# Feed-forward up stage: the seven-product chunks widened from 4..20 to 3..21, with the work around them rearranged across SP, Pool, ACT, DVE and PE, and idle products added in the pooling layer

A Trainium2 kernel in raw Bass, reviewed for correctness before it was run.

## The reference

~~~python
import math
import jax, jax.numpy as jnp
from jax import lax
import numpy as np
D_MODEL = 1024
BATCH = 1
SEQ = 512
DEPTH = 4
N_MIXERS = 3
N_ATTN_LAYERS = (DEPTH + 2) // 3
N_CONV_LAYERS = (DEPTH + 1) // 3
N_POOL_LAYERS = DEPTH // 3
N_HEADS = 8
HEAD_DIM = D_MODEL // N_HEADS // 2
ROT_DIM = HEAD_DIM // 4
ROPE_THETA = 500000.0
Q_BLOCK = 128
LAMBDA_STD = 0.1
CONV_WIDTH = 31
POOL_WINDOWS = (2, 4, 8, 16)
N_POOL_GROUPS = len(POOL_WINDOWS)
POOL_GROUP = D_MODEL // N_POOL_GROUPS
D_FF = int(math.ceil(8 * D_MODEL / 3 / 256) * 256)
ALPHA = float((2 * DEPTH) ** 0.25)
BETA = float((8 * DEPTH) ** -0.25)
LN_EPS = 1e-5
kernel_name = 'hybrid_diffattn_conformer_pool_deepnorm'
def _layer_norm(x, g, b):
    x32 = x.astype(jnp.float32)
    mu = jnp.mean(x32, axis=-1, keepdims=True)
    var = jnp.mean(jnp.square(x32 - mu), axis=-1, keepdims=True)
    y = (x32 - mu) * lax.rsqrt(var + LN_EPS) * g.astype(jnp.float32) + b.astype(jnp.float32)
    return y.astype(x.dtype)
def _rms_norm(x, g):
    x32 = x.astype(jnp.float32)
    y = x32 * lax.rsqrt(jnp.mean(jnp.square(x32), axis=-1, keepdims=True) + LN_EPS) * g.astype(jnp.float32)
    return y.astype(x.dtype)
def _rope_tables(seq, dtype):
    inv_freq = ROPE_THETA ** (-jnp.arange(0, ROT_DIM, 2, dtype=jnp.float32) / ROT_DIM)
    pos = jnp.arange(seq, dtype=jnp.float32)
    ang = pos[:, None] * inv_freq[None, :]
    return jnp.cos(ang).astype(dtype), jnp.sin(ang).astype(dtype)
def _partial_rope(x, cos, sin):
    half = ROT_DIM // 2
    c = cos[None, :, None, None, :]
    s = sin[None, :, None, None, :]
    x1 = x[..., :half]
    x2 = x[..., half:ROT_DIM]
    return jnp.concatenate([x1 * c - x2 * s, x2 * c + x1 * s, x[..., ROT_DIM:]], axis=-1)
def _diff_attention(x, wqkv, wo, lam, subln_g, cos, sin, lambda_init):
    B, S, _ = x.shape
    qkv = x @ wqkv
    q, k, v = jnp.split(qkv, 3, axis=-1)
    q = _partial_rope(q.reshape(B, S, N_HEADS, 2, HEAD_DIM), cos, sin)
    k = _partial_rope(k.reshape(B, S, N_HEADS, 2, HEAD_DIM), cos, sin)
    v = v.reshape(B, S, N_HEADS, 2 * HEAD_DIM)
    lam32 = lam.astype(jnp.float32)
    lam_full = (jnp.exp(jnp.sum(lam32[0] * lam32[1])) - jnp.exp(jnp.sum(lam32[2] * lam32[3]))
                + lambda_init)
    scale = HEAD_DIM ** -0.5
    n_blocks = S // Q_BLOCK
    q_blocks = q.reshape(B, n_blocks, Q_BLOCK, N_HEADS, 2, HEAD_DIM).transpose(1, 0, 2, 3, 4, 5)
    starts = jnp.arange(n_blocks, dtype=jnp.int32) * Q_BLOCK
    k_pos = jnp.arange(S, dtype=jnp.int32)
    def one_block(args):
        q_blk, start = args
        s = jnp.einsum('bqhmd,bkhmd->bhmqk', q_blk, k).astype(jnp.float32) * scale
        q_pos = start + jnp.arange(Q_BLOCK, dtype=jnp.int32)
        causal = k_pos[None, :] <= q_pos[:, None]
        s = jnp.where(causal, s, -1e30)
        p = jax.nn.softmax(s, axis=-1)
        a = p[:, :, 0] - lam_full * p[:, :, 1]
        return jnp.einsum('bhqk,bkhe->bqhe', a.astype(v.dtype), v)
    o = lax.map(one_block, (q_blocks, starts))
    o = o.transpose(1, 0, 2, 3, 4).reshape(B, S, N_HEADS, 2 * HEAD_DIM)
    o = _rms_norm(o, subln_g) * (1.0 - lambda_init)
    return o.reshape(B, S, N_HEADS * 2 * HEAD_DIM) @ wo
def _conformer_conv(x, pw1_w, pw1_b, dw_w, dw_b, ln_g, ln_b, pw2_w, pw2_b):
    h = x @ pw1_w + pw1_b
    a, gate = jnp.split(h, 2, axis=-1)
    h = a * jax.nn.sigmoid(gate)
    h = lax.conv_general_dilated(
        h, dw_w[:, None, :].astype(h.dtype), window_strides=(1,),
        padding=[(CONV_WIDTH - 1, 0)],
        dimension_numbers=('NWC', 'WIO', 'NWC'),
        feature_group_count=D_MODEL) + dw_b
    h = jax.nn.silu(_layer_norm(h, ln_g, ln_b))
    return h @ pw2_w + pw2_b
def _multiscale_pool(x, pool_w, pool_b, pool_scale):
    B, S, D = x.shape
    x32 = x.astype(jnp.float32)
    csum = jnp.concatenate([jnp.zeros((B, 1, D), jnp.float32), jnp.cumsum(x32, axis=1)], axis=1)
    t_idx = jnp.arange(S, dtype=jnp.int32)
    outs = []
    for g, w in enumerate(POOL_WINDOWS):
        cg = csum[..., g * POOL_GROUP:(g + 1) * POOL_GROUP]
        upper = cg[:, 1:]
        lower = jnp.concatenate([jnp.zeros((B, w - 1, POOL_GROUP), jnp.float32),
                                 cg[:, :S - w + 1]], axis=1)
        count = jnp.minimum(t_idx + 1, w).astype(jnp.float32)[None, :, None]
        outs.append((upper - lower) / count)
    pooled = (jnp.concatenate(outs, axis=-1) - x32).astype(x.dtype)
    y = jnp.einsum('bsgc,gcd->bsgd', pooled.reshape(B, S, N_POOL_GROUPS, POOL_GROUP), pool_w)
    return (y.reshape(B, S, D) + pool_b) * pool_scale
def _swiglu(x, w13, w2):
    h = x @ w13
    g, u = jnp.split(h, 2, axis=-1)
    return (jax.nn.silu(g) * u) @ w2
def setup_inputs(seed: int = 0) -> dict:
    key = jax.random.key(seed)
    ks = jax.random.split(key, 24)
    D = D_MODEL
    f32 = jnp.float32
    nrm = lambda k, shape, s: jax.random.normal(k, shape, f32) * s
    return {
        'x': nrm(ks[0], (BATCH, SEQ, D), 1.0),
        'attn_wqkv': nrm(ks[1], (N_ATTN_LAYERS, D, 3 * D), D ** -0.5),
        'attn_wo': nrm(ks[2], (N_ATTN_LAYERS, D, D), BETA * D ** -0.5),
        'attn_lambda': nrm(ks[3], (N_ATTN_LAYERS, 4, HEAD_DIM), LAMBDA_STD),
        'attn_subln_g': 1.0 + nrm(ks[4], (N_ATTN_LAYERS, 2 * HEAD_DIM), 0.02),
        'conv_pw1_w': nrm(ks[5], (N_CONV_LAYERS, D, 2 * D), D ** -0.5),
        'conv_pw1_b': nrm(ks[6], (N_CONV_LAYERS, 2 * D), 0.02),
        'conv_dw_w': nrm(ks[7], (N_CONV_LAYERS, CONV_WIDTH, D), CONV_WIDTH ** -0.5),
        'conv_dw_b': nrm(ks[8], (N_CONV_LAYERS, D), 0.02),
        'conv_ln_g': 1.0 + nrm(ks[9], (N_CONV_LAYERS, D), 0.02),
        'conv_ln_b': nrm(ks[10], (N_CONV_LAYERS, D), 0.02),
        'conv_pw2_w': nrm(ks[11], (N_CONV_LAYERS, D, D), BETA * D ** -0.5),
        'conv_pw2_b': nrm(ks[12], (N_CONV_LAYERS, D), 0.02),
        'pool_w': nrm(ks[13], (N_POOL_LAYERS, N_POOL_GROUPS, POOL_GROUP, POOL_GROUP), BETA * POOL_GROUP ** -0.5),
        'pool_b': nrm(ks[14], (N_POOL_LAYERS, D), 0.02),
        'pool_scale': 1.0 + nrm(ks[15], (N_POOL_LAYERS, D), 0.1),
        'ffn_w13': nrm(ks[16], (DEPTH, D, 2 * D_FF), D ** -0.5),
        'ffn_w2': nrm(ks[17], (DEPTH, D_FF, D), BETA * D_FF ** -0.5),
        'ln1_g': 1.0 + nrm(ks[18], (DEPTH, D), 0.02),
        'ln1_b': nrm(ks[19], (DEPTH, D), 0.02),
        'ln2_g': 1.0 + nrm(ks[20], (DEPTH, D), 0.02),
        'ln2_b': nrm(ks[21], (DEPTH, D), 0.02),
    }
def reference(x, attn_wqkv, attn_wo, attn_lambda, attn_subln_g,
              conv_pw1_w, conv_pw1_b, conv_dw_w, conv_dw_b, conv_ln_g, conv_ln_b,
              conv_pw2_w, conv_pw2_b, pool_w, pool_b, pool_scale,
              ffn_w13, ffn_w2, ln1_g, ln1_b, ln2_g, ln2_b):
    cos, sin = _rope_tables(x.shape[1], x.dtype)
    for i in range(DEPTH):
        mixer, j = i % N_MIXERS, i // N_MIXERS
        if mixer == 0:
            lambda_init = 0.8 - 0.6 * math.exp(-0.3 * i)
            h = _diff_attention(x, attn_wqkv[j], attn_wo[j], attn_lambda[j], attn_subln_g[j],
                                cos, sin, lambda_init)
        elif mixer == 1:
            h = _conformer_conv(x, conv_pw1_w[j], conv_pw1_b[j], conv_dw_w[j], conv_dw_b[j],
                                conv_ln_g[j], conv_ln_b[j], conv_pw2_w[j], conv_pw2_b[j])
        else:
            h = _multiscale_pool(x, pool_w[j], pool_b[j], pool_scale[j])
        x = _layer_norm(ALPHA * x + h, ln1_g[i], ln1_b[i])
        x = _layer_norm(ALPHA * x + _swiglu(x, ffn_w13[i], ffn_w2[i]), ln2_g[i], ln2_b[i])
    return x
_drawn_inputs = setup_inputs
def setup_inputs(seed=0):
    import zlib
    import numpy as np
    out = dict(_drawn_inputs(seed))
    spreads = {}
    factors = {'attn_lambda': 5.94,
     'attn_subln_g': 22.256,
     'conv_pw1_b': 8.0,
     'conv_dw_b': 8.0,
     'conv_ln_g': 24.937,
     'conv_ln_b': 23.495,
     'conv_pw2_b': 4.548,
     'pool_b': 4.57,
     'pool_scale': 3.584}
    for name, (base, spread) in spreads.items():
        noise = np.random.default_rng([zlib.crc32(name.encode()), seed]).standard_normal(out[name].shape)
        drawn = base * np.exp(spread * noise) if base else spread * noise
        out[name] = __import__('jax').numpy.asarray(drawn.astype(out[name].dtype))
    for name, factor in factors.items():
        out[name] = (out[name] * factor).astype(out[name].dtype)
    return out
~~~

## The kernel before

This version passed the check below.

Parts that the change does not touch are left out, as marked.

~~~python
import math
from contextlib import ExitStack
import numpy as np
import concourse.bass as bass
from concourse import mybir
D, SEQ, DEPTH = 1024, 512, 4
P = 128
KD = D // P
TB = SEQ // P
BANK = 512
HEADS, HD = 8, 64
ROT = HD // 4
CONV_W = 31
PAD = CONV_W - 1
WINDOWS = (2, 4, 8, 16)
DFF = int(math.ceil(8 * D / 3 / 256) * 256)
FC = DFF // P
ALPHA = float((2 * DEPTH) ** 0.25)
EPS = 1e-5
RING = 4
LEAD = 2
TAIL = 4
ORDER = (2, 3, 0, 1)
UNIT = 8 * P
IN_ORDER = (0, 1, 2, 3)
PE_TAPS = (10, 10, 10, 10, 10, 10, 10, 10)
DIAGS = 16
FREE_TAPS = 4
SEVEN_FROM, SEVEN_TO = 4, 20
SEVENS = SEVEN_TO - SEVEN_FROM
HALF = SEQ // 2
MIXER = ("attention", "convolution", "pooling")
UNITS = {"attention": (("v", KD), ("qk", 2 * HEADS), ("wo", KD)),
         "convolution": (("pw1", 2 * KD), ("pw2", KD)),
         "pooling": ()}
def lambda_init(i):
    return 0.8 - 0.6 * math.exp(-0.3 * i)
def tap_starts(stream):
    starts = [0]
    for c in range(stream, KD, 2):
        starts.append(starts[-1] + CONV_W - PE_TAPS[c])
    return starts
def order_of(n):
    around_pooling = n // 2 < DEPTH and (MIXER[n // 2 % 3] == "pooling" and n % 2 == 0
                                         or n % 2 == 1 and n // 2 + 1 < DEPTH and MIXER[(n // 2 + 1) % 3] == "pooling")
    return IN_ORDER if around_pooling else ORDER
def to_pooling(b):
    return b % 2 == 0 and 0 < b < 2 * DEPTH and MIXER[b // 2 % 3] == "pooling"
def turned_before(b):
    return sum(TB for k in range(b) if not to_pooling(k))
def first_units():
# ... lines 52 to 57 left out
AHEAD = 2
AHEAD_STAGES = ("v", "pw1", "up")
# ... lines 60 to 85 left out
FORM_NUMBER = {f: n + 1 for n, f in enumerate(form_order())}
FORMS = len(FORM_NUMBER)
G_A1, G_S1, G_S23, G_A22, G_S4 = range(5)
FORM_GROUP = {"A11": G_A1, "A12": G_A1, "S1": G_S1, "S2": G_S23, "S3": G_S23, "A22": G_A22, "S4": G_S4}
FORM_PLACE = {"A11": (0, 0), "A12": (0, 1), "S2": (1, 0), "S3": (1, 1), "A22": (2, 0), "S4": (2, 1), "S1": (3, 0)}
# ... lines 91 to 107 left out
C_IDENT, C_MASK, C_COS, C_SIN = 0, P, 2 * P, 2 * P + SEQ
C_ALL = C_SIN + SEQ
GROUPS = len(WINDOWS)
EDGE = max(WINDOWS)
B_FIRST, B_EDGE = GROUPS * P, 2 * GROUPS * P
B_ALL = B_EDGE + GROUPS * EDGE
def build(nc, x, wqkv, wo, lam, pw1, cln_g, cln_b, pw2, pw2_b, pool_w, pool_b, pool_s, w13, w2, g1, b1, g2, b2,
          columns, constants, bands, out):
    f32, f32r, bf16 = mybir.dt.float32, mybir.dt.float32r, mybir.dt.bfloat16
    ALU, ACT, AX = mybir.AluOpType, mybir.ActivationFunctionType, mybir.AxisListType
# ... lines 118 to 120 left out
    def sb(name, shape, dt=f32):
        return ctx.enter_context(nc.sbuf_tensor(name, shape, dt))
    def sem(name):
        return ctx.enter_context(nc.semaphore(name))
# ... lines 125 to 196 left out
    ps = ctx.enter_context(nc.psum_tensor("ps", [P, 8, BANK], f32))
    T_BANK, S_BANK = 3, 4
# ... lines 199 to 280 left out
    def _(sp):
        def load(u, src, i=None):
            r = u % RING
            step = 0 if i is None else i * RING
            if u >= RING:
                sp.wait_ge(w_hi_done, step + (u - RING + 1))
                sp.wait_ge(w_lo_done, step + (u - RING + 1))
            sp.dma_start(raw[:, r, :] if len(src.shape) == 2 else raw[:, r, :].rearrange("p (k n) -> p k n", n=src.shape[2]),
                         src).then_inc(raw_loaded[r], 16)
# ... lines 290 to 310 left out
        def load_up(i):
            u0 = unit0[i, "up"]
            for c in range(FC):
                for h in range(2):
                    u = u0 + 2 * c + h
                    src = by_columns(w13[i], h * DFF + c * P)
                    if SEVEN_FROM <= c - 2 < SEVEN_TO:
                        p = SEVENS * i + c - 2 - SEVEN_FROM
                        sp.wait_ge(form_lo[G_S4], p + 1)
                        sp.wait_ge(form_lo[G_S1], p + 1)
                        sp.dma_start(raw[:, u % RING, :].rearrange("p (k n) -> p k n", n=P), src).then_inc(raw_loaded[u % RING], 16)
                    else:
                        load(u, src)
        def load_x(t):
            sp.dma_start(x_nat[:, t, :], x[t * P:(t + 1) * P, :]).then_inc(x_loaded[t], 16)
        def load_v(i, c):
            load(unit0[i, "v"] + c, wqkv[i // 3, c * P:(c + 1) * P, 2 * D:3 * D])
        sp.dma_start(ident, constants[:, C_IDENT:C_IDENT + P]).then_inc(ident_loaded, 16)
        load_x(ORDER[0])
        load_x(ORDER[1])
# ... lines 331 to 334 left out
        for c in range(2, RING):
            load_v(0, c)
        sp.dma_start(cst[:, P:C_ALL], constants[:, P:C_ALL]).then_inc(cst_loaded, 16)
        for i in range(DEPTH):
            j = i // 3
            mixer = MIXER[i % 3]
            if mixer == "attention":
                for c in range(0 if i else RING, KD):
                    load_v(i, c)
                load_pairs(wqkv[j], unit0[i, "qk"], HEADS, 0, D)
                load_rows(wo[j], unit0[i, "wo"], KD)
            elif mixer == "convolution":
                load_pairs(pw1[j], unit0[i, "pw1"], KD, 0, D)
                load_rows(pw2[j], unit0[i, "pw2"], KD)
            load_up(i)
            load_rows(w2[i], unit0[i, "down"], FC)
        for s, t in enumerate(order_of(2 * DEPTH - 1)[:TB - 1]):
            sp.wait_ge(x_new, TB * (2 * DEPTH - 1) + s + 1)
            sp.dma_start(out[t * P:(t + 1) * P, :], x_nat[:, t, :]).then_inc(stored, 16)
        t = order_of(2 * DEPTH - 1)[TB - 1]
        for h in range(2):
            sp.wait_ge(x_new, TB * 2 * DEPTH + h)
            sp.dma_start(out[t * P:(t + 1) * P, h * BANK:(h + 1) * BANK], x_nat[:, t, h * BANK:(h + 1) * BANK]).then_inc(stored, 16)
        sp.wait_ge(stored, 16 * (TB + 1))
    @block.gpsimd
    def _(pool):
        nc.gpsimd.memset(neg_half[:, :], -0.5).then_inc(setup_pool, 1)
        pool.wait_ge(raw_loaded[RING - 1], 16)
        pool.dma_start(cols[:, :], columns).then_inc(col_loaded, 16)
# ... lines 364 to 368 left out
        for i in range(DEPTH):
            mixer = MIXER[i % 3]
            for half, (g, b) in enumerate(((g1, b1), (g2, b2))):
# ... lines 372 to 375 left out
                pool.dma_start(ln_gb[:, 1, :], b[i:i + 1, :].to_broadcast([P, D])).then_inc(ln_loaded, 16)
                if half == 1 and i + 1 < DEPTH and MIXER[(i + 1) % 3] == "convolution":
                    j = (i + 1) // 3
                    pool.dma_start(mix_gb[:, 1, :], pw2_b[j:j + 1, :].to_broadcast([P, D])).then_inc(mix_loaded, 16)
                if half == 0 and mixer == "attention":
                    with pool.Fori(0, HEADS) as h:
                        pool.wait_ge(o_ms_done, h + (heads + 1))
                        nc.gpsimd.tensor_tensor(o_rstd[:, :], o_ms[:, :], neg_half[:, :], ALU.pow).then_inc(o_rstd_done, 1)
                    heads += HEADS
                if half == 1:
                    pool.wait_ge(xT_hi_done, turned_before(n + 1))
                    pool.wait_ge(xT_lo_done, turned_before(n + 1))
                    for r, (k0, at) in enumerate(((4, HALF), (0, HALF), (0, 0), (4, 0))):
                        nc.gpsimd.tensor_tensor(t_raw[:, r, :, :], xT_hi[:, k0:k0 + 4, at:at + HALF].bitcast(f32),
                                                xT_lo[:, k0:k0 + 4, at:at + HALF].bitcast(f32), ALU.add).then_inc(t_raw_done, 1)
                    for p in range(SEVENS):
                        m, (ug, uu) = SEVENS * i + p, seven_units(i, p)
                        top, low = raw[:, ug % RING, :], raw[:, uu % RING, :]
                        pool.wait_ge(raw_loaded[uu % RING], loaded(uu))
                        nc.gpsimd.tensor_tensor(low[:, 0:BANK], low[:, 0:BANK], low[:, BANK:2 * BANK], ALU.add).then_inc(form_sum, 1)
                        pool.wait_ge(raw_loaded[ug % RING], loaded(ug))
                        pool.wait_ge(form_sum, 4 * m + 1)
                        if m:
                            pool.wait_ge(form_lo[G_S23], m)
                        nc.gpsimd.tensor_tensor(s23[:, 0, :], low[:, 0:BANK], top[:, 0:BANK], ALU.subtract).then_inc(form_sum, 1)
                        pool.wait_ge(form_sum, 4 * m + 2)
                        nc.gpsimd.tensor_tensor(s23[:, 1, :], low[:, BANK:2 * BANK], s23[:, 0, :], ALU.subtract).then_inc(form_sum, 1)
                        pool.wait_ge(form_lo[G_A1], m + 1)
                        nc.gpsimd.tensor_tensor(top[:, BANK:2 * BANK], top[:, BANK:2 * BANK], s23[:, 0, :], ALU.subtract).then_inc(form_sum, 1)
                if to_pooling(n + 1):
                    j = (i + 1) // 3
                    pool.dma_start(mix_gb[:, 0, :], pool_s[j:j + 1, :].to_broadcast([P, D])).then_inc(mix_loaded, 16)
                    pool.dma_start(mix_gb[:, 1, :], pool_b[j:j + 1, :].to_broadcast([P, D])).then_inc(mix_loaded, 16)
                    pool.wait_ge(form_used, FORMS * (i + 1))
                    for k in range(2):
                        pool.dma_start(pool_wt[:, k, :].rearrange("p (g n) -> p g n", g=GROUPS),
# ... lines 412 to 414 left out
                    pool.wait_ge(mix_loaded, 80)
                    nc.gpsimd.tensor_tensor(mix_gb[:, 1, :], mix_gb[:, 1, :], mix_gb[:, 0, :], ALU.mult).then_inc(pool_step, 1)
                    pool.wait_ge(pool_step, steps + 1)
                    nc.gpsimd.tensor_scalar(mix_gb[:, 1, :], mix_gb[:, 1, :], 1.0 / ALPHA, 1.0, ALU.mult, ALU.mult).then_inc(pool_step, 1)
                    steps += 2
                    pool.wait_ge(pool_step, steps)
                    pool.wait_ge(ln_loaded, 32 * (n + 1))
                    nc.gpsimd.tensor_tensor(ln_gb[:, 1, :], ln_gb[:, 1, :], mix_gb[:, 1, :], ALU.add).then_inc(bias_folded, 1)
                    pool.wait_ge(pool_loaded, 64)
                    for k in range(2):
                        nc.gpsimd.tensor_tensor(pool_wt[:, k, :], pool_wt[:, k, :], mix_gb[:, 0, :], ALU.mult).then_inc(pool_scaled, 1)
                if half == 0 and mixer == "convolution":
                    pool.wait_ge(mix_loaded, 16)
# ... lines 428 to 430 left out
                    for t in ORDER:
                        nc.gpsimd.tensor_scalar(x_nat[:, t, :], x_nat[:, t, :], ALPHA, 1.0, ALU.mult, ALU.mult).then_inc(pool_step, 1)
                        steps += 1
                        pool.wait_ge(pool_step, steps)
                        nc.gpsimd.tensor_tensor(x_nat[:, t, :], x_nat[:, t, :], mix_gb[:, 1, :], ALU.add).then_inc(resid_ready, 1)
                    for s in range(TB):
                        pool.wait_ge(cvar_done, s + 1)
# ... lines 438 to 444 left out
    def _(act):
        def split_w(u, i=None, scale=RING):
            r = u % RING
            step = 0 if i is None else i * scale
            turns = 0 if i is None else i * (16 * (scale // RING))
            act.wait_ge(raw_loaded[r], turns + loaded(u))
            if slot_user_before(u) is not None:
                act.wait_ge(w_used, step + (slot_user_before(u) + 1))
            nc.scalar.activation(weight_hi(u), raw[:, r, :], ACT.Copy).then_inc(w_hi_done, 1)
        def split_a(src, slot):
            nc.scalar.activation(a_hi[:, slot, :], src, ACT.Copy).then_inc(a_hi_done, 1)
        def transposed(b, s):
# ... lines 457 to 461 left out
            else:
                nc.scalar.activation(xT_hi[:, :, t * P:(t + 1) * P], src, ACT.Copy).then_inc(xT_hi_done, 1)
        def up(i, stage, n, func, bias, ahead_of_last=None):
            u0, g0, bank = unit0[i, stage], gated_before(i, stage), up_bank(i, stage)
            which = 0 if stage == "up" else 1
            last_done = (lambda: None)
            def pair(c, it=None):
                for k in range(1 if c == 0 else 0, 2):
                    split_w(u0 + 2 * c + LEAD + k, it)
                step = 0 if it is None else it * RING
                act.wait_ge(w_used, step + (u0 + 2 * c + which + 1))
                if g0 + c >= 2:
                    act.wait_ge(gated, (0 if it is None else it * 2) + (g0 + c - 1))
                kind = dict(bias=bias(c)) if bias else {}
                nc.scalar.activation(gate[:, c % 2, :], ps[:, bank + 2 * (c % 2) + which, :], func, **kind).then_inc(gate_done, 1)
            def activated(c):
                act.wait_ge(w_used, u0 + 2 * c + which + 1)
                act.wait_ge(gated, g0 + c - 1)
                nc.scalar.activation(gate[:, c % 2, :], ps[:, bank + 2 * (c % 2) + which, :], func).then_inc(gate_done, 1)
            def turned_hi(r):
                act.wait_ge(t_sum_done, 4 * i + r + 1)
                nc.scalar.activation(t_hi[:, (T3, T1, T2, T4)[r], :, :], t_raw[:, (T3, T1, T2, T4)[r], :, :], ACT.Copy).then_inc(t_hi_done, 1)
            def form_high(p, g):
                m, (ug, uu) = SEVENS * i + p, seven_units(i, p)
                top, low = raw[:, ug % RING, :], raw[:, uu % RING, :]
                if g == G_A1:
                    act.wait_ge(raw_loaded[ug % RING], loaded(ug))
                    free, src, to = "A12", top, w_hi[:, seven_slot(i, 0), :]
                elif g == G_S1:
                    act.wait_ge(form_sum, 4 * m + 1)
# ... lines 492 to 501 left out
                if p:
                    act.wait_ge(form_used, used(i, p - 1, free))
                else:
                    act.wait_ge(w_used, u0 + 2 * SEVEN_FROM - RING + {"A12": 1, "S3": 2, "A22": 3, "S4": 3, "S1": 4}[free])
                nc.scalar.activation(to, src, ACT.Copy).then_inc(form_hi[g], 1)
            def keep_first(p):
                act.wait_ge(form_used, used(i, p, "A11"))
                if p > 1:
                    act.wait_ge(c21_done, SEVENS * i + p - 1)
                nc.scalar.activation(sums_kept(i)[0][:, p % 2, :], ps[:, seven_bank(i), 0:HALF], ACT.Copy).then_inc(kept, 1)
            def first_tokens(p):
                c = SEVEN_FROM + p
                act.wait_ge(form_used, used(i, p, "A12"))
                act.wait_ge(gated, g0 + c - 1)
                nc.scalar.activation(gate[:, c % 2, 0:HALF], ps[:, seven_bank(i), 0:HALF], func).then_inc(head_done, 1)
            def last_tokens(p):
                c = SEVEN_FROM + p
                act.wait_ge(c12_done, SEVENS * i + p + 1)
                nc.scalar.activation(gate[:, c % 2, HALF:SEQ], gate[:, c % 2, HALF:SEQ], func).then_inc(gate_done, 1)
            if bias is None:
                for c in range(2):
                    pair(c)
                act.wait_ge(w_used, u0 + AHEAD)
                turned_hi(0)
                turned_hi(1)
                split_w(u0 + 2 * SEVEN_FROM - 2)
                turned_hi(2)
                turned_hi(3)
                split_w(u0 + 2 * SEVEN_FROM - 1)
                activated(SEVEN_FROM - 2)
                form_high(0, G_A1)
                form_high(0, G_S23)
                activated(SEVEN_FROM - 1)
                form_high(0, G_A22)
                form_high(0, G_S4)
                form_high(0, G_S1)
                keep_first(0)
                first_tokens(0)
                for p in range(1, SEVENS):
                    form_high(p, G_A1)
                    form_high(p, G_S1)
                    form_high(p, G_S23)
                    keep_first(p)
                    form_high(p, G_A22)
                    form_high(p, G_S4)
                    last_tokens(p - 1)
                    first_tokens(p)
                after = u0 + 2 * SEVEN_TO
                act.wait_ge(form_used, used(i, SEVENS - 1, "A12"))
                split_w(after)
                act.wait_ge(form_used, used(i, SEVENS - 1, "S3"))
                split_w(after + 1)
                act.wait_ge(form_used, used(i, SEVENS - 1, "S4"))
                split_w(after + 2)
                last_tokens(SEVENS - 1)
                act.wait_ge(gated, g0 + SEVEN_TO)
                split_w(after + 3)
                activated(n - 2)
                for c in range(2):
                    act.wait_ge(gated, g0 + c + 1)
                    split_a(hid[:, c * SEQ:(c + 1) * SEQ], c)
                pair(n - 1)
            else:
                for c in range(n - 1):
                    pair(c)
                ahead_of_last()
                pair(n - 1)
        def down(i, stage, n, base, arrived):
            u0 = unit0[i, stage]
            def chunk(c, it=None):
                arrived(c, it)
                if c >= RING:
                    act.wait_ge(w_used, (0 if it is None else it * RING) + (u0 + c - RING + 1))
                src = hid[:, base + c * SEQ:base + (c + 1) * SEQ] if it is None else \
                    hid[:, bass.ds(it * (RING * SEQ) + (base + c * SEQ), SEQ)]
# ... lines 577 to 590 left out
        def blocks(i, half):
# ... lines 592 to 601 left out
            if to_pooling(b):
                act.wait_ge(a_lo_done, chunks_before(i, "down") + FC)
            elif half or MIXER[i % 3] != "pooling":
                for k in range(AHEAD):
# ... lines 606 to 624 left out
        for i in range(DEPTH):
            mixer = MIXER[i % 3]
            if mixer == "attention":
# ... lines 628 to 635 left out
                for t in range(TB):
                    if t < TB - 1:
                        act.wait_ge(v_ready, (TB - 1) * (i // 3) + t + 1)
                    else:
                        act.wait_ge(w_used, unit0[i, "v"] + KD)
                    nc.scalar.activation(v_nat[:, t, :].rearrange("p (b n) -> p b n", b=2), ps[:, 2 * t:2 * t + 2, :],
                                         ACT.Copy).then_inc(v_done, 1)
# ... lines 643 to 768 left out
    def _(dve):
# ... lines 770 to 902 left out
        for i in range(DEPTH):
            mixer = MIXER[i % 3]
            if mixer == "attention":
# ... lines 906 to 913 left out
                PER = 2 * (4 * 2 + 2)
# ... lines 915 to 1020 left out
            elif mixer == "convolution":
# ... lines 1022 to 1047 left out
                ALONE, PACE = 8, 6
                totals = [starts[0][-1], starts[1][-1]]
                x_at, y_at = 0, 0
                for c in range(KD):
                    for k in range(1 if c == 0 else 0, 2):
                        split_w(u0 + 2 * c + LEAD + k)
                    if c == 1:
                        dve.wait_ge(gated, g0 + 1)
                        for m in range(ALONE):
                            tap(0, m)
# ... lines 1058 to 1060 left out
                    if c >= 2:
                        dve.wait_ge(gated, g0 + c)
                        for m in range(PACE):
                            tap(1, y_at + m)
                            tap(0, x_at + m)
                        x_at, y_at = x_at + PACE, y_at + PACE
                    if c < KD - 1:
                        glued(c)
                dve.wait_ge(gated, g0 + KD)
                while y_at < totals[1]:
                    tap(1, y_at)
# ... lines 1072 to 1075 left out
                def centred(s, t):
# ... lines 1077 to 1080 left out
                    link(nc.vector.bn_aggr(mean_var[:, s % 2, :], stats[:, s % 2, :, :].rearrange("p h n -> p (h n)")))
                    nc.vector.tensor_scalar(var_eps[:, s % 2:s % 2 + 1], mean_var[:, s % 2, 1:2], EPS, None, ALU.add).then_inc(cvar_done, 1)
                    if s == 0:
                        dve.wait_ge(mix_loaded, 48)
                    nc.vector.scalar_tensor_tensor(z_nat(t), ps[:, 2 * t:2 * t + 2, :].rearrange("p b n -> p (b n)"),
                                                   mean_var[:, s % 2, 0:1], cln_g_rows, ALU.subtract, ALU.mult).then_inc(ccentred, 1)
                def scaled(s, t):
                    dve.wait_ge(crstd_done, s + 1)
                    dve.wait_ge(ccentred, s + 1)
                    nc.vector.scalar_tensor_tensor(z_nat(t), z_nat(t), rstd[:, s % 2:s % 2 + 1], cln_b_rows,
                                                   ALU.mult, ALU.add).then_inc(cnormed, 1)
                def back_lo(s, t):
                    dve.wait_ge(chi_done, s + 1)
                    src = ps[:, 2 * t:2 * t + 2, :].rearrange("p b (k n) -> p (b k) n", n=P)
                    at = slice(t * P, (t + 1) * P)
                    nc.vector.tensor_tensor(xT_lo[:, :, at], src, xT_hi[:, :, at].bitcast(f32), ALU.subtract).then_inc(clo_done, 1)
                w0 = unit0[i, "pw2"]
                for c in range(LEAD, RING):
# ... lines 1099 to 1111 left out
            bank = up_bank(i, "up")
            def pair(c, it=None):
                for k in range(1 if c == 0 else 0, 2):
                    split_w(u0 + 2 * c + LEAD + k, it)
                dve.wait_ge(gate_done, (0 if it is None else it * 2) + (g0 + c + 1))
                dve.wait_ge(w_used, (0 if it is None else it * RING) + (u0 + 2 * c + 2))
                dst = hid[:, c * SEQ:(c + 1) * SEQ] if it is None else hid[:, bass.ds(it * (2 * SEQ) + c * SEQ, SEQ)]
                nc.vector.tensor_tensor(dst, gate[:, c % 2, :], ps[:, bank + 2 * (c % 2) + 1, :], ALU.mult).then_inc(gated, 1)
            def gating(c):
                dve.wait_ge(gate_done, g0 + c + 1)
                dve.wait_ge(w_used, u0 + 2 * c + 2)
                nc.vector.tensor_tensor(hid[:, c * SEQ:(c + 1) * SEQ], gate[:, c % 2, :], ps[:, bank + 2 * (c % 2) + 1, :], ALU.mult).then_inc(gated, 1)
            def token_sums():
                r22, r12, r11, r21 = (t_raw[:, r, :, :] for r in range(4))
                dve.wait_ge(t_raw_done, 4 * i + 2)
                nc.vector.tensor_tensor(r22, r22, r12, ALU.subtract).then_inc(t_sum_done, 1)
                dve.wait_ge(t_raw_done, 4 * i + 3)
                nc.vector.tensor_tensor(r12, r12, r11, ALU.subtract).then_inc(t_sum_done, 1)
                dve.wait_ge(t_sum_done, 4 * i + 2)
                nc.vector.tensor_tensor(r11, r22, r11, ALU.add).then_inc(t_sum_done, 1)
                dve.wait_ge(t_raw_done, 4 * i + 4)
                dve.wait_ge(t_sum_done, 4 * i + 3)
                nc.vector.tensor_tensor(r21, r21, r11, ALU.subtract).then_inc(t_sum_done, 1)
            def turned_lo(r):
                dve.wait_ge(t_hi_done, 4 * i + r + 1)
                nc.vector.tensor_tensor(t_lo[:, r, :, :], t_raw[:, r, :, :], t_hi[:, r, :, :].bitcast(f32), ALU.subtract).then_inc(t_lo_done, 1)
            def form_low(p, g):
                m, (ug, uu) = SEVENS * i + p, seven_units(i, p)
# ... lines 1140 to 1145 left out
                else:
                    f = {G_S1: "S1", G_A22: "A22", G_S4: "S4"}[g]
                    src = {G_S1: low[:, 0:BANK], G_A22: low[:, BANK:2 * BANK], G_S4: top[:, BANK:2 * BANK]}[g]
                    hi, to = form(w_hi, i, f), form(w_lo, i, f)
                nc.vector.tensor_tensor(to, src, hi.bitcast(f32), ALU.subtract).then_inc(form_lo[g], 1)
            X, Y, Z = seven_bank(i), seven_bank(i) + 1, seven_bank(i) + 2
            firsts, (u2, u3) = sums_kept(i)[0], (sums_kept(i)[1][:, h, :] for h in range(2))
            def make_u2(p):
                dve.wait_ge(kept, SEVENS * i + p + 1)
                dve.wait_ge(form_used, used(i, p, "S2"))
                nc.vector.tensor_tensor(u2, firsts[:, p % 2, :], ps[:, Y, 0:HALF], ALU.add).then_inc(u2_done, 1)
            def make_u3_c22(p):
                c = SEVEN_FROM + p
                dve.wait_ge(form_used, used(i, p, "S3"))
                nc.vector.tensor_tensor(u3, firsts[:, p % 2, :], ps[:, Y, 0:HALF], ALU.add).then_inc(u3_done, 1)
                dve.wait_ge(u3_done, SEVENS * i + p + 1)
                nc.vector.tensor_tensor(hid[:, c * SEQ + HALF:(c + 1) * SEQ], u3, ps[:, Z, 0:HALF], ALU.add).then_inc(c22_done, 1)
            def make_c21(p):
                c = SEVEN_FROM + p
                dve.wait_ge(form_used, used(i, p, "A22"))
                nc.vector.tensor_tensor(hid[:, c * SEQ:c * SEQ + HALF], firsts[:, p % 2, :], ps[:, Y, 0:HALF], ALU.add).then_inc(c21_done, 1)
            def make_c12(p):
                c = SEVEN_FROM + p
                dve.wait_ge(form_used, used(i, p, "S4"))
                dve.wait_ge(u2_done, SEVENS * i + p + 1)
                nc.vector.tensor_tensor(gate[:, c % 2, HALF:SEQ], u2, ps[:, Z, 0:HALF], ALU.add).then_inc(c12_done, 1)
            def gating_seven(p):
                c = SEVEN_FROM + p
                dve.wait_ge(gate_done, g0 + c + 1)
                dve.wait_ge(c21_done, SEVENS * i + p + 1)
                dve.wait_ge(c22_done, SEVENS * i + p + 1)
                both = hid[:, c * SEQ:(c + 1) * SEQ]
                nc.vector.tensor_tensor(both, gate[:, c % 2, :], both, ALU.mult).then_inc(gated, 1)
            pair(0)
            split_w(u0 + 4)
            split_w(u0 + 5)
            token_sums()
            gating(1)
            split_w(u0 + 6)
            split_w(u0 + 7)
            for r in range(4):
                turned_lo(r)
            form_low(0, G_A1)
            gating(2)
            form_low(0, G_S23)
            form_low(0, G_A22)
            form_low(0, G_S4)
            gating(3)
            form_low(0, G_S1)
            make_u2(0)
            for p in range(1, SEVENS):
                form_low(p, G_A1)
                make_u3_c22(p - 1)
                form_low(p, G_S1)
                form_low(p, G_S23)
                make_c21(p - 1)
                form_low(p, G_A22)
                make_c12(p - 1)
                form_low(p, G_S4)
                gating_seven(p - 1)
                make_u2(p)
            after, last = u0 + 2 * SEVEN_TO, SEVENS - 1
            split_w(after)
            make_u3_c22(last)
            split_w(after + 1)
            make_c21(last)
            make_c12(last)
            split_w(after + 2)
            gating_seven(last)
            split_w(after + 3)
            gating(FC - 2)
            for c in range(2):
                split_a(hid[:, c * SEQ:(c + 1) * SEQ], c, chunks_before(i, "down") + c + 1)
            pair(FC - 1)
            down(i, "down", FC, 0)
            blocks(i, 1, unit0[i, "down"] + FC - 1)
    @block.tensor
    def _(pe):
        def exact(dst, lhs, rhs, start, stop, check=False):
            nc.tensor.matmul(dst, lhs[0], rhs[0], start=start, stop=False, skip_group_check=check)
            nc.tensor.matmul(dst, lhs[0], rhs[1], start=False, stop=False, skip_group_check=check)
            return nc.tensor.matmul(dst, lhs[1], rhs[0], start=False, stop=stop, skip_group_check=check)
        def split_ready(u, it=None):
            step = 0 if it is None else it * RING
            pe.wait_ge(w_hi_done, step + (u + 1))
            pe.wait_ge(w_lo_done, step + (u + 1))
        def up_unit(u, bank, it=None, part=None):
            if not part:
                split_ready(u, it)
# ... lines 1235 to 1238 left out
            if part in (None, 3):
                m.then_inc(w_used, 1)
        def up_columns(u, bank, at):
            split_ready(u)
            for k in range(KD):
# ... lines 1244 to 1246 left out
        def up(i, stage, n):
            u0, g0, bank = unit0[i, stage], gated_before(i, stage), up_bank(i, stage)
            b = 2 * i + (stage == "up")
            def pair(c, it=None):
                if g0 + c >= 2:
                    pe.wait_ge(gated, (0 if it is None else it * 2) + (g0 + c - 1))
                for s in range(2):
                    up_unit(u0 + 2 * c + s, bank + 2 * (c % 2) + s, it)
            turned(b)
            for k in range(AHEAD + 1):
                up_columns(u0 + k, bank + k, second_half(b)).then_inc(w_used, 1)
            up_unit(u0 + AHEAD + 1, bank + AHEAD + 1)
            X, Y, Z = seven_bank(i), seven_bank(i) + 1, seven_bank(i) + 2
# ... lines 1260 to 1265 left out
            def product(p, f):
                m, g = SEVENS * i + p, FORM_GROUP[f]
                pe.wait_ge(form_hi[g], m + 1)
                pe.wait_ge(form_lo[g], m + 1)
                if f == "A11" and p:
                    pe.wait_ge(head_done, m)
# ... lines 1272 to 1352 left out
        def ahead(b, k):
            if k == 0:
                pe.wait_ge(xT_hi_done, turned_before(b) + 2)
                pe.wait_ge(xT_lo_done, turned_before(b) + 2)
            i, stage = b // 2, "up" if b % 2 else UNITS[MIXER[b // 2 % 3]][0][0]
            u0 = unit0[i, stage]
# ... lines 1359 to 1370 left out
        def down(i, stage, n, bank_free):
# ... lines 1372 to 1375 left out
            def chunk(c, it=None):
                chunk_ready(a0 + c + 1, it)
                split_ready(u0 + c, it)
                for s, t in enumerate(first_banks):
                    if c == 0 and s == 2:
                        bank_free()
                    m = down_block(acts(c), u0 + c, t, c == 0, False)
                m.then_inc(w_used, 1)
            body = n - TAIL
            k = body % RING if body % RING else RING
# ... lines 1386 to 1392 left out
        def down_end(i, stage, n):
# ... lines 1394 to 1400 left out
            for s, t in enumerate(order_of(b - 1)):
                if b == 2 * DEPTH and s == TB - 1:
                    for h in range(2):
                        at = slice(h * BANK, (h + 1) * BANK)
                        for c in range(body, n):
                            lhs = [a[:, t * P:(t + 1) * P] for a in acts(c)]
                            m = exact(ps[:, 2 * t + h, :], lhs, (weight_hi(u0 + c)[:, at], weight_lo(u0 + c)[:, at]), False, c == n - 1)
                            if h:
                                m.then_inc(w_used, 1)
                        if h == 0:
                            m.then_inc(y_ready, 1)
                    continue
                for c in range(body, n):
                    if s == 0:
                        chunk_ready(a0 + c + 1)
                        split_ready(u0 + c)
                    m = down_block(acts(c), u0 + c, t, False, c == n - 1)
                    if s == TB - 1:
                        m.then_inc(w_used, 1)
                if s < TB - 1:
                    m.then_inc(y_ready, 1)
                if s and to_pooling(b):
                    pool_turn(b, s - 1)
                elif s in (1, 2) and b < 2 * DEPTH:
                    turn(b, s - 1)
            if b < 2 * DEPTH and not to_pooling(b):
                turns_end(b)
        def idle_products(n):
            for _ in range(n):
                nc.tensor.matmul(ps[:, 3, :], zeros[:, 0:P], zeros[:, 0:BANK], start=True, stop=True)
        pe.wait_ge(zeroed, 1)
        idle_products(8)
        pe.wait_ge(ident_loaded, 16)
        turn(0, 0)
        turn(0, 1)
        idle_products(8)
        turns_end(0)
        heads = 0
        for i in range(DEPTH):
            mixer = MIXER[i % 3]
            if mixer == "attention":
                u0, H0 = unit0[i, "qk"], heads
                v0 = unit0[i, "v"]
                turned(2 * i)
                for c in range(AHEAD + 1):
                    for t in order_of(2 * i - 1)[2:]:
                        m = v_block(v0, c, t)
                    m.then_inc(w_used, 1)
                for c in range(AHEAD + 1, KD):
                    split_ready(v0 + c)
                    for t in range(TB):
                        m = v_block(v0, c, t)
                        if c == KD - 1 and t < TB - 1:
                            m.then_inc(v_ready, 1)
                    m.then_inc(w_used, 1)
                pe.wait_ge(v_done, TB * (i // 3) + 1)
                def at(it, n, base):
# ... lines 1458 to 1598 left out
            elif mixer == "convolution":
# ... lines 1600 to 1627 left out
                for n in range(FREE_TAPS):
                    pe.wait_ge(diag_done, n + 1)
                    for t in range(TB // 2):
                        tap(n, t)
                pe.wait_ge(gated, g0 + KD)
                for n in range(FREE_TAPS):
                    for t in range(TB // 2, TB):
# ... lines 1635 to 1652 left out
                def first_units_of(s):
# ... lines 1654 to 1656 left out
                    for c in range(RING):
# ... lines 1658 to 1660 left out
                        if s == TB - 1:
                            m.then_inc(w_used, 1)
                def later_units(s):
                    t = ORDER[s]
                    for c in range(RING, KD):
# ... lines 1666 to 1668 left out
                        if s == TB - 1:
                            m.then_inc(w_used, 1)
                    if s < TB - 1:
                        m.then_inc(y_ready, 1)
# ... lines 1673 to 1687 left out
            else:
# ... lines 1689 to 1694 left out
                            m = nc.tensor.matmul(ps[:, 2 * t + g // 2, half:half + 2 * P], pT[:, 2 * g + part, t * P:(t + 1) * P],
                                                 pool_wt[:, part, g * 2 * P:(g + 1) * 2 * P],
                                                 start=g % 2 == 0 and part == 0, stop=g % 2 == 1 and part == 1)
                    m.then_inc(y_ready if t < TB - 1 else pw_done, 1)
                pe.wait_ge(pool_scaled, 2)
                pooled_out(0)
                pool_turn(b - 1, TB - 1)
                pooled_out(1)
                pooled_out(2)
                turn(b, 0)
                pooled_out(3)
                turn(b, 1)
                turns_end(b)
            up(i, "up", FC)
            g0 = gated_before(i, "up")
            down(i, "down", FC, lambda: pe.wait_ge(gated, g0 + FC))
    ctx.close()
def constants_of_the_shapes():
    c = np.zeros((P, C_ALL), np.float32)
    c[:, C_IDENT:C_IDENT + P] = np.eye(P)
    c[:, C_MASK:C_MASK + P] = np.where(np.arange(P)[None, :] > np.arange(P)[:, None], -1e30, 0.0)
    half = ROT // 2
    inv_freq = np.float32(500000.0) ** (-np.arange(0, ROT, 2, dtype=np.float32) / np.float32(ROT))
    angle = np.arange(SEQ, dtype=np.float32)[None, :] * inv_freq.astype(np.float32)[:, None]
    c[:, C_COS:C_COS + SEQ] = 1.0
# ... lines 1720 to 1734 left out
def kernel(**inputs):
# ... lines 1736 to 1760 left out
    for name, v in send.items():
        arrays[f"in_{name}"] = np.ascontiguousarray(v)
        aps[name] = nc.dram_tensor(f"in_{name}", v.shape, mybir.dt.from_np(v.dtype), kind="ExternalInput").ap()
    out = nc.dram_tensor("out", (SEQ, D), mybir.dt.float32, kind="ExternalOutput").ap()
# ... lines 1765 to 1768 left out
~~~

## The change

Two more of the 22 feed-forward chunks go through the seven-product (Winograd) scheme, so only chunks 0, 1, 2 and 21 stay ordinary. The whole-token sums move from Pool to DVE, and the entry and exit sequences on ACT and DVE are rewritten for the new bounds, with the first two down units split at the exit. SP waits for the last forms before it loads down weights over their raw slots. In the pooling layer PE runs 14 products on a re-zeroed buffer to stay busy between the second transpose and the rest.

~~~diff
--- before.py
+++ after.py
@@ -25,9 +25,9 @@
 IN_ORDER = (0, 1, 2, 3)
 PE_TAPS = (10, 10, 10, 10, 10, 10, 10, 10)
 DIAGS = 16
 FREE_TAPS = 4
-SEVEN_FROM, SEVEN_TO = 4, 20
+SEVEN_FROM, SEVEN_TO = 3, 21
 SEVENS = SEVEN_TO - SEVEN_FROM
 HALF = SEQ // 2
 MIXER = ("attention", "convolution", "pooling")
 UNITS = {"attention": (("v", KD), ("qk", 2 * HEADS), ("wo", KD)),
@@ -346,8 +346,10 @@
             elif mixer == "convolution":
                 load_pairs(pw1[j], unit0[i, "pw1"], KD, 0, D)
                 load_rows(pw2[j], unit0[i, "pw2"], KD)
             load_up(i)
+            sp.wait_ge(form_lo[G_S4], SEVENS * (i + 1))
+            sp.wait_ge(form_lo[G_S1], SEVENS * (i + 1))
             load_rows(w2[i], unit0[i, "down"], FC)
         for s, t in enumerate(order_of(2 * DEPTH - 1)[:TB - 1]):
             sp.wait_ge(x_new, TB * (2 * DEPTH - 1) + s + 1)
             sp.dma_start(out[t * P:(t + 1) * P, :], x_nat[:, t, :]).then_inc(stored, 16)
@@ -384,11 +386,8 @@
                     heads += HEADS
                 if half == 1:
                     pool.wait_ge(xT_hi_done, turned_before(n + 1))
                     pool.wait_ge(xT_lo_done, turned_before(n + 1))
-                    for r, (k0, at) in enumerate(((4, HALF), (0, HALF), (0, 0), (4, 0))):
-                        nc.gpsimd.tensor_tensor(t_raw[:, r, :, :], xT_hi[:, k0:k0 + 4, at:at + HALF].bitcast(f32),
-                                                xT_lo[:, k0:k0 + 4, at:at + HALF].bitcast(f32), ALU.add).then_inc(t_raw_done, 1)
                     for p in range(SEVENS):
                         m, (ug, uu) = SEVENS * i + p, seven_units(i, p)
                         top, low = raw[:, ug % RING, :], raw[:, uu % RING, :]
                         pool.wait_ge(raw_loaded[uu % RING], loaded(uu))
@@ -475,9 +474,10 @@
                 kind = dict(bias=bias(c)) if bias else {}
                 nc.scalar.activation(gate[:, c % 2, :], ps[:, bank + 2 * (c % 2) + which, :], func, **kind).then_inc(gate_done, 1)
             def activated(c):
                 act.wait_ge(w_used, u0 + 2 * c + which + 1)
-                act.wait_ge(gated, g0 + c - 1)
+                if g0 + c >= 2:
+                    act.wait_ge(gated, g0 + c - 1)
                 nc.scalar.activation(gate[:, c % 2, :], ps[:, bank + 2 * (c % 2) + which, :], func).then_inc(gate_done, 1)
             def turned_hi(r):
                 act.wait_ge(t_sum_done, 4 * i + r + 1)
                 nc.scalar.activation(t_hi[:, (T3, T1, T2, T4)[r], :, :], t_raw[:, (T3, T1, T2, T4)[r], :, :], ACT.Copy).then_inc(t_hi_done, 1)
@@ -518,18 +518,14 @@
                 c = SEVEN_FROM + p
                 act.wait_ge(c12_done, SEVENS * i + p + 1)
                 nc.scalar.activation(gate[:, c % 2, HALF:SEQ], gate[:, c % 2, HALF:SEQ], func).then_inc(gate_done, 1)
             if bias is None:
-                for c in range(2):
-                    pair(c)
-                act.wait_ge(w_used, u0 + AHEAD)
-                turned_hi(0)
-                turned_hi(1)
-                split_w(u0 + 2 * SEVEN_FROM - 2)
-                turned_hi(2)
-                turned_hi(3)
-                split_w(u0 + 2 * SEVEN_FROM - 1)
-                activated(SEVEN_FROM - 2)
+                for k in range(AHEAD + 1, 2 * SEVEN_FROM):
+                    split_w(u0 + k)
+                activated(0)
+                activated(1)
+                for r in range(4):
+                    turned_hi(r)
                 form_high(0, G_A1)
                 form_high(0, G_S23)
                 activated(SEVEN_FROM - 1)
                 form_high(0, G_A22)
@@ -545,23 +541,22 @@
                     form_high(p, G_A22)
                     form_high(p, G_S4)
                     last_tokens(p - 1)
                     first_tokens(p)
-                after = u0 + 2 * SEVEN_TO
-                act.wait_ge(form_used, used(i, SEVENS - 1, "A12"))
+                after, last = u0 + 2 * SEVEN_TO, SEVENS - 1
+                act.wait_ge(form_used, used(i, last, "A12"))
                 split_w(after)
-                act.wait_ge(form_used, used(i, SEVENS - 1, "S3"))
+                act.wait_ge(form_used, used(i, last, "S3"))
                 split_w(after + 1)
-                act.wait_ge(form_used, used(i, SEVENS - 1, "S4"))
-                split_w(after + 2)
-                last_tokens(SEVENS - 1)
-                act.wait_ge(gated, g0 + SEVEN_TO)
-                split_w(after + 3)
-                activated(n - 2)
+                last_tokens(last)
+                act.wait_ge(form_used, used(i, last, "S4"))
                 for c in range(2):
                     act.wait_ge(gated, g0 + c + 1)
                     split_a(hid[:, c * SEQ:(c + 1) * SEQ], c)
-                pair(n - 1)
+                    if c:
+                        act.wait_ge(gated, g0 + SEVEN_TO)
+                    split_w(after + 2 + c)
+                activated(n - 1)
             else:
                 for c in range(n - 1):
                     pair(c)
                 ahead_of_last()
@@ -1120,8 +1115,15 @@
             def gating(c):
                 dve.wait_ge(gate_done, g0 + c + 1)
                 dve.wait_ge(w_used, u0 + 2 * c + 2)
                 nc.vector.tensor_tensor(hid[:, c * SEQ:(c + 1) * SEQ], gate[:, c % 2, :], ps[:, bank + 2 * (c % 2) + 1, :], ALU.mult).then_inc(gated, 1)
+            def tokens_whole():
+                turns = turned_before(2 * i + 2)
+                dve.wait_ge(xT_hi_done, turns)
+                dve.wait_ge(xT_lo_done, turns)
+                for r, (k0, at) in enumerate(((4, HALF), (0, HALF), (0, 0), (4, 0))):
+                    nc.vector.tensor_tensor(t_raw[:, r, :, :], xT_hi[:, k0:k0 + 4, at:at + HALF].bitcast(f32),
+                                            xT_lo[:, k0:k0 + 4, at:at + HALF].bitcast(f32), ALU.add).then_inc(t_raw_done, 1)
             def token_sums():
                 r22, r12, r11, r21 = (t_raw[:, r, :, :] for r in range(4))
                 dve.wait_ge(t_raw_done, 4 * i + 2)
                 nc.vector.tensor_tensor(r22, r22, r12, ALU.subtract).then_inc(t_sum_done, 1)
@@ -1175,23 +1177,22 @@
                 dve.wait_ge(c21_done, SEVENS * i + p + 1)
                 dve.wait_ge(c22_done, SEVENS * i + p + 1)
                 both = hid[:, c * SEQ:(c + 1) * SEQ]
                 nc.vector.tensor_tensor(both, gate[:, c % 2, :], both, ALU.mult).then_inc(gated, 1)
-            pair(0)
-            split_w(u0 + 4)
-            split_w(u0 + 5)
+            for k in range(AHEAD + 1, 2 * SEVEN_FROM - 1):
+                split_w(u0 + k)
+            tokens_whole()
+            gating(0)
             token_sums()
-            gating(1)
-            split_w(u0 + 6)
-            split_w(u0 + 7)
+            split_w(u0 + 2 * SEVEN_FROM - 1)
             for r in range(4):
                 turned_lo(r)
             form_low(0, G_A1)
-            gating(2)
+            gating(SEVEN_FROM - 2)
             form_low(0, G_S23)
             form_low(0, G_A22)
             form_low(0, G_S4)
-            gating(3)
+            gating(SEVEN_FROM - 1)
             form_low(0, G_S1)
             make_u2(0)
             for p in range(1, SEVENS):
                 form_low(p, G_A1)
@@ -1207,17 +1208,18 @@
             after, last = u0 + 2 * SEVEN_TO, SEVENS - 1
             split_w(after)
             make_u3_c22(last)
             split_w(after + 1)
+            if to_pooling(2 * i + 2):
+                dve.wait_ge(form_lo[G_S23], SEVENS * (i + 1))
+                nc.vector.memset(zeros[:, :], 0.0).then_inc(zeroed, 1)
             make_c21(last)
             make_c12(last)
-            split_w(after + 2)
             gating_seven(last)
-            split_w(after + 3)
-            gating(FC - 2)
             for c in range(2):
                 split_a(hid[:, c * SEQ:(c + 1) * SEQ], c, chunks_before(i, "down") + c + 1)
-            pair(FC - 1)
+                split_w(after + 2 + c)
+            gating(FC - 1)
             down(i, "down", FC, 0)
             blocks(i, 1, unit0[i, "down"] + FC - 1)
     @block.tensor
     def _(pe):
@@ -1424,11 +1426,11 @@
                 elif s in (1, 2) and b < 2 * DEPTH:
                     turn(b, s - 1)
             if b < 2 * DEPTH and not to_pooling(b):
                 turns_end(b)
-        def idle_products(n):
+        def idle_products(n, bank=3):
             for _ in range(n):
-                nc.tensor.matmul(ps[:, 3, :], zeros[:, 0:P], zeros[:, 0:BANK], start=True, stop=True)
+                nc.tensor.matmul(ps[:, bank, :], zeros[:, 0:P], zeros[:, 0:BANK], start=True, stop=True)
         pe.wait_ge(zeroed, 1)
         idle_products(8)
         pe.wait_ge(ident_loaded, 16)
         turn(0, 0)
@@ -1703,8 +1705,11 @@
                 pooled_out(2)
                 turn(b, 0)
                 pooled_out(3)
                 turn(b, 1)
+                pe.wait_ge(zeroed, 2)
+                pe.wait_ge(xT_lo_done, turned_before(b) + 1)
+                idle_products(14, 0)
                 turns_end(b)
             up(i, "up", FC)
             g0 = gated_before(i, "up")
             down(i, "down", FC, lambda: pe.wait_ge(gated, g0 + FC))
~~~

## The check

The check is the build for the chip, then a run in the instruction-level simulator with its race detector on. The run must end, and the outputs must be finite and agree with the reference within bounds. The ways it can end:

A. it passes
B. a data race: two accesses to the same memory (SBUF, PSUM or DRAM) that nothing orders, a PSUM bank conflict among them
C. a semaphore race: a wait that different increments can meet, or an increment or clear that is not ordered with a wait and can change what the wait sees
D. deadlock or hang: instructions wait on each other for ever, whether the build finds the cycle, the simulator stops, or the run times out
E. NaN or inf turns up in an output or on the way
F. wrong values: finite, but they differ from the reference by more than the check allows
G. a read of memory that was never written or still holds another tile's data, or an access out of bounds
H. the build refuses the kernel: no space, an operand or instruction that the hardware rules do not allow, or a check of the builder such as low-precision accumulation
I. the chip stops the program with an error

## The review, before the run

FC is 22 and SEVENS is now 18. Units u0+6..u0+41 are seven-product units and `after` is u0+42. `after+k` falls on the same slot as form slot k, as before.

**Raw slots.** `load_up` reaches c=21, whose wait is p+1 = 17 within the layer, which frees chunk 19. Chunk 20's slots (units 40, 41) are now reused by down units 0 and 1. The new waits on `form_lo[G_S4]` and `form_lo[G_S1]` at `SEVENS * (i + 1)` cover exactly that. DVE runs A22 before S4, and Pool and ACT reads come before through `form_sum` and `form_hi`. Safe.

**Entry, weight slots.** Units 0..2 are split earlier; both engines then split 3, 4, 5. The first forms wait for w_used at u0+3, u0+4, u0+5 and u0+6, which are the last users of the four slots.

**Entry, cycle check.** PE `pair(2)` needs gated g0+1 and split 5. DVE gives `gating(0)`, then `token_sums`, then split 5, none of which needs `pair(2)`. ACT reaches `activated(2)` after A1 and S23, which need only units 0..3. No cycle.

**Dropped wait.** `act.wait_ge(w_used, u0 + AHEAD)` is gone, but `activated(1)` waits for u0+3, which is stronger. The guard `g0 + c >= 2` avoids a negative target in layer 0.

**Token sums on DVE.** `tokens_whole` uses the same xT counts that Pool used: turned_before(2i+2) = 8, 16, 20, 28. `token_sums` still waits on `t_raw_done`, so same-engine reads after writes are ordered.

**Exit, weight slots.**
- Slots 0, 1 and 2 wait for A12, S3 and S4.
- Slot 3, and whatever is kept beside S1, waits for gated g0+21 before `after+3`.
- `split_a` follows the S4 wait, so the products of the last chunk are over.

**Exit, cycle check.** ACT `last_tokens` needs c12, which DVE issues after split 43. DVE `gating_seven` needs `last_tokens`. ACT split 45 needs `gating_seven`. The chain is acyclic.

**PSUM at the start of down.** PE `pair(21)` waits only for gated g0+20, so chunk 20 may still be in its banks. Down unit 0 needs `split_ready(u0+44)`. DVE now does that split after `gating_seven(last)`, which follows every DVE read of X, Y and Z. ACT's reads of X also come before its split 44. Safe.

**Counts.** gate_done and gated are 3+18+1 = 22 per layer. First-half and last-half tokens use gate[c % 2] with waits written in c or in p, so the odd start is harmless.

**Re-zeroed buffer (least trust).** The wait on `form_lo[G_S23]` suggests `zeros` shares memory with `s23`; the allocation is not visible.
- The memset waits for 36 in layer 1.
- Pool's last read of s23 makes S4, which DVE has already seen through `form_hi`.
- PE waits for zeroed 2, reached only in layer 1, since only to_pooling(4) holds.
- Pool rewrites s23 in layer 2 only after xT_hi_done and xT_lo_done reach 20. That needs `turns_end`, which follows the idle products in PE order. The Pool waits that look left over do this job.

**Idle bank 0.** The Trainium skill's PSUM page makes any two engines on one bank and quadrant a collision.
- The order around pooling is 0..3, and visible code puts token block t in banks 2t and 2t+1, so the first turn holds banks 0 and 1.
- `pe.wait_ge(xT_lo_done, turned_before(b) + 1)` is 17, after ACT and DVE have read them.
- All `pooled_out` calls are issued earlier, so DVE can reach that low part without `turns_end`.

**Residual risk.** Hidden code must be written in SEVEN_FROM and SEVEN_TO: `seven_slot`, PE's pairs around the products, and the place where the skipped units enter w_hi_done, w_lo_done and w_used. The visible uses of these are parametric. Numerics barely change.

A 77%, B 8%, C 3%, D 6%, E 1%, F 2%, G 1%, H 2%, I 0%

Forecast: A.

## The result

The version passed the check. It also gave the right result on a Trainium2 chip.

## An earlier try

An earlier version of this change failed with a data race:

~~~text
RaceCondition: Single-core race (core 0)
WRITE(raw) without proper synchronization with prior op READ(raw) which is Pool instruction #103, but this WRITE is only synchronized with Pool instructions through #101. The current op is SDMA packets on HWDGE queue of SP (qSPDynamicHW) engines 0,1,2,3,4,5,6,7,8,9,10,11,12,13,14,15 (#82 on engine 0).
Prior Instruction I-1507 :  PL TensorTensor wait:S[form_lo2]>=17 out=[dt.float32@s23_set:[[1024, 128], [1, 512]]] in=[dt.float32@raw_set+1024:[[4096, 128], [1, 512]], dt.float32@raw_set:[[4096, 128], [1, 512]]] op=AluOpType.subtract  update:S[form_sum]++1
Current Instruction I-333 :  SP DMACopy wait:S[w_lo_done]>=73 out=[dt.float32@raw_set:[[4096, 128], [1, 1024]]] in=[dt.float32@in_w2_set:[[1024, 128], [1, 1024]]] queue=qSPDynamicHW mode=Copy oob_is_err=True cce_op=AluOpType.bypass single_packet=False ant_dge_precooked=True  update:S[raw_loaded0]+=16
~~~

From that version to this one:

~~~diff
--- before.py
+++ after.py
@@ -341,18 +341,20 @@
             if mixer == "attention":
                 for c in range(0 if i else RING, KD):
                     load_v(i, c)
                 load_pairs(wqkv[j], unit0[i, "qk"], HEADS, 0, D)
                 load_rows(wo[j], unit0[i, "wo"], KD)
             elif mixer == "convolution":
                 load_pairs(pw1[j], unit0[i, "pw1"], KD, 0, D)
                 load_rows(pw2[j], unit0[i, "pw2"], KD)
             load_up(i)
+            sp.wait_ge(form_lo[G_S4], SEVENS * (i + 1))
+            sp.wait_ge(form_lo[G_S1], SEVENS * (i + 1))
             load_rows(w2[i], unit0[i, "down"], FC)
         for s, t in enumerate(order_of(2 * DEPTH - 1)[:TB - 1]):
             sp.wait_ge(x_new, TB * (2 * DEPTH - 1) + s + 1)
             sp.dma_start(out[t * P:(t + 1) * P, :], x_nat[:, t, :]).then_inc(stored, 16)
         t = order_of(2 * DEPTH - 1)[TB - 1]
         for h in range(2):
             sp.wait_ge(x_new, TB * 2 * DEPTH + h)
             sp.dma_start(out[t * P:(t + 1) * P, h * BANK:(h + 1) * BANK], x_nat[:, t, h * BANK:(h + 1) * BANK]).then_inc(stored, 16)
         sp.wait_ge(stored, 16 * (TB + 1))
~~~

## Which parts matter

Each of these was run through the same check:

- the change without its part at lines 388 to 479 (from `for r, (k0, at) in enumerate(((4, HALF), (0, HALF), (0, 0), (4, 0))):`) of the kernel before: was refused by the build ("ValueError: I-2590: sem-ge-imm wait on semaphore #121 (gated) compares with -1, which the hardware reads as unsigned 4294967295. A wait value must be between 0 and 2147483647. /   line 1773, in kernel: r = run_bass_kernel_spmd(nc, [arrays], core_ids=[0])")
- the change without its part at lines 522 to 563 (from `for c in range(2):`) of the kernel before: failed with a data race ("RaceCondition: Single-core race (core 0) / READ(raw) without proper synchronization with prior op WRITE(raw) that updates raw_loaded0 to 176, but this READ only waited on raw_loaded0 >= 160. The prior op is SDMA packets on HWDGE queue of SP (qSPDynamicHW) engines 0,1,2,3,4,5,6,7,8,9,10,11,12,13,14,15 (#46 on engine 0). / Prior Instruction I-225 :  SP DMACopy wait:S[w_lo_done]>=37 out=[dt.float32@raw_set:[[4096, 128], [128, 8], [1, 128]]] in=[dt.float32@in_w13_set+512:[[5632, 128], [720896, 8], [1, 128]]] queue=qSPDynamicHW mode=Copy oob_is_err=True cce_o")
- the change without its part at lines 1211 to 1707 (from `make_c21(last)`) of the kernel before: failed with a data race ("RaceCondition: Single-core race (core 0) / READ(raw) without proper synchronization with prior op WRITE(raw) that updates raw_loaded0 to 336, but this READ only waited on raw_loaded0 >= 320. The prior op is SDMA packets on HWDGE queue of SP (qSPDynamicHW) engines 0,1,2,3,4,5,6,7,8,9,10,11,12,13,14,15 (#86 on engine 0). / Prior Instruction I-384 :  SP DMACopy out=[dt.float32@raw_set:[[4096, 128], [1, 1024]], R64[SP_bcreg0_lo:SP_bcreg0_hi]] in=[dt.float32@in_w2_set:R[SP_tmp_382][[1024, 128], [1, 1024]], R64[SP_bcreg0_lo:SP_bcreg0_hi]] queue=qSPDynamicHW mo")

## Why

The version holds because, as far as the printed lines show, each hand-over that moved with the bounds is ordered by a wait or by an engine's own order, and no unit is split twice. An earlier try and two runs with a part left out show these as races; a third shows the guard as a build refusal.

**Raw slots at the end of the up stage.** Before the change, down unit 0 took its slot from unit u0+40, an ordinary unit that ACT and DVE split. With `SEVEN_TO` at 21 that unit belongs to chunk 20, a seven-product chunk, which Pool, ACT and DVE read as forms. The last wait in `load_up` comes at c = 21, where p + 1 is 17 in layer 0, and reaches no further than chunk 19.

The earlier try failed exactly there. The Pool subtract carries `wait:S[form_lo2]>=17`. By `pool.wait_ge(form_lo[G_S23], m)` that is m = 17, the last seven-product chunk of layer 0. The SP load carries `w_lo_done]>=73`, which by `u - RING + 1` is unit 76, the first down unit with u0 = 32. That wait did not order the Pool read.

The repair is the pair of waits on `form_lo[G_S4]` and `form_lo[G_S1]` at `SEVENS * (i + 1)`. DVE issues A1, S1, S23, A22 and S4 in that order for p of 1 or more. Pool's other reads of both units come before its S4 step in Pool's own order; the lines by which the S4 forms on ACT and DVE wait for that step are left out.

**Each unit split once.** ACT splits units 3, 4, 5 by `range(AHEAD + 1, 2 * SEVEN_FROM)`. DVE splits 3 and 4 in its loop and 5 after `token_sums()`. Both end on `after` to `after+3`, which are 42 to 45.

With the old ACT sequence kept, `pair(1)` splits u0+4 and u0+5, and the two later `split_w` calls with `2 * SEVEN_FROM - 2` and `- 1` name the same units again. The run reports a read that waited for raw_loaded0 of 160 against a load that makes it 176. At 16 per load these are units 36 and 40, so the second split of u0+4 fits. The reading instruction is cut off, so this is an inference.

With the old DVE exit kept, `split_w(after + 2)` and `pair(FC - 1)` both split u0+44. The figures 320 and 336 are units 76 and 80, which fits again.

**First chunk in layer 0.** `activated(0)` now reaches `g0 + c - 1` with g0 = 0. The run that left out `if g0 + c >= 2`, and kept the Pool adds as well, was refused by the build for a wait on `gated` with -1.

**Exit order.** ACT waits for S4 of the last chunk before unit 44, and for `gated` at g0 + 21 before unit 45. DVE splits 44 only after `gating_seven(last)`. PE needs both halves of a unit in `split_ready`, so the down products follow the last reads of the seven-product banks. A split of 44 placed before those reads would leave them to `chunk_ready`, whose lines are left out; not run.

**Token sums.** `tokens_whole` waits on the counts Pool used, `turned_before(2 * i + 2)`, and `token_sums` still waits on `t_raw_done`.

**Zeros and bank 0.** PE waits for `zeroed` at 2 and `xT_lo_done` at `turned_before(b) + 1` before `idle_products(14, 0)`. The passing run found no race here.

**Not settled.** No run drops only the zeros wait, the `xT_lo_done` wait or the Pool waits that stay after the adds left. The run without lines 1211 to 1707 removed the memset and the new idle products too, but stopped at the race described above. Whether `zeros` shares bytes with `s23`, and how the seven-product units enter `w_hi_done` and `w_lo_done`, stands in lines left out.

## On a chip

The version also gave the right result on a Trainium2 chip, which goes beyond the simulator pass but shows no more than the timing of that run. The Trainium skill's PSUM page says the hardware neither arbitrates nor stalls on a bank collision, so the idle products in bank 0 rest on the waits in the code. Whether those products keep the PE clock up, or save any time, rests on nothing shown.

## The review in hindsight

The forecast was right. The step that decided it is "Chunk 20's slots (units 40, 41) are now reused by down units 0 and 1. The new waits on `form_lo[G_S4]` and `form_lo[G_S1]` at `SEVENS * (i + 1)` cover exactly that." It counted that `load_up` stops at 17 and named the gap those waits close. The earlier try, which lacked only those two lines, raced at that place.

"The guard `g0 + c >= 2` avoids a negative target in layer 0" was also confirmed, by the build refusal.

One thin spot is the repeated split. The entry lists units 3, 4, 5 for both engines, which closes it there. For the exit the review checks when units 42 to 45 may be split, but never says that dropping `pair(FC - 1)` is what keeps 44 and 45 from being split twice, although the race in the run without that part fits it.

The place given least trust, the re-zeroed buffer, was traced through its waits. No run tests those waits one by one.

## What to carry to other kernels

When a bound that separates two ways of handling a chunk moves, find every later load whose slot is now last used by the other kind, and check that its wait counts the new readers. Here the split counters did not order the Pool read of that slot, and waits on the form counters had to be added. List every unit each engine splits, because a helper that also splits ahead can name a unit twice, and the second read can race with the next load. Evaluate wait values at the first chunk of the first layer, where a target such as `g0 + c - 1` can turn negative.
